# A change to a kernel

A Trainium2 kernel in raw Bass. Each change is traced through the code before it is run; then its result is given, and at the end why.

## The inputs

From the reference program:

~~~python
D_MODEL = 1024
BATCH = 1
SEQ = 256
DEPTH = 1
D_CONV = D_MODEL // 2
D_POOL = D_MODEL // 2
D_SC = D_MODEL // 2
CONV_A_K = 31
SC_K = 3
POOL_WINDOWS = (2, 4, 8, 16)
N_POOL_GROUPS = len(POOL_WINDOWS)
POOL_GROUP_DIM = D_POOL // N_POOL_GROUPS
POOL_OUT_DIM = D_MODEL // N_POOL_GROUPS
MAX_WINDOW = max(POOL_WINDOWS)
N_BRANCH = 3
PROJ_SPLITS = (D_CONV, 2 * D_CONV, 2 * D_CONV + D_POOL, 2 * D_CONV + D_POOL + D_SC,
               2 * D_CONV + D_POOL + 2 * D_SC, 2 * D_CONV + D_POOL + 3 * D_SC)
D_IN_PROJ = 2 * D_CONV + D_POOL + 3 * D_SC + N_BRANCH * D_MODEL
N_MEM = 256
XATTN_HEADS = 4
XATTN_HEAD_DIM = D_MODEL // XATTN_HEADS
MOE_GROUPS = 4
EXPERTS_PER_GROUP = 4
N_EXPERTS = MOE_GROUPS * EXPERTS_PER_GROUP
EXPERT_TOP_K = 2
D_EXPERT = D_MODEL // 4
EPS = 1e-6
GRID_W = 64
ATT_HEADS = 8
ATT_KV_HEADS = 2
ATT_HEAD_DIM = 64
ATT_Q_DIM = ATT_HEADS * ATT_HEAD_DIM
ATT_KV_DIM = ATT_KV_HEADS * ATT_HEAD_DIM
ATT_BLOCK = 128
ROPE_THETA = 10000.0
X_HEADS = 4
def setup_inputs(seed=0):
    out = dict(first_inputs(seed))
    for name, value in second_inputs(seed + 1).items():
        if name != "x":
            out[name + "_2"] = value
    return out
def setup_inputs(seed=0):
    import zlib
    import numpy as np
    out = dict(_drawn_inputs(seed))
    spreads = {}
    factors = {'pool_scale': 3.448,
     'norm_x_g': 8.0,
     'norm_mem_g': 3.503,
     'b_rg': 28.109,
     'b_re': 22.265,
     'q_norm_g_2': 8.0,
     'k_norm_g_2': 6.54,
     'conv_b_2': 3.912,
     'hg_lb_2': 2.778,
     'hg_out_norm_g_2': 3.006}
    for name, (base, spread) in spreads.items():
        noise = np.random.default_rng([zlib.crc32(name.encode()), seed]).standard_normal(out[name].shape)
        drawn = base * np.exp(spread * noise) if base else spread * noise
        out[name] = jnp.asarray(drawn.astype(out[name].dtype))
    for name, factor in factors.items():
        out[name] = (out[name] * factor).astype(out[name].dtype)
    return out
~~~

## The kernel

This version passes the check below. Parts that the changes do not touch are left out, as marked.

~~~python
from contextlib import ExitStack
import numpy as np
import concourse.bass as bass
from concourse import mybir
ALU = mybir.AluOpType
ACT = mybir.ActivationFunctionType
F32 = mybir.dt.float32
F32R = mybir.dt.float32r
BF16 = mybir.dt.bfloat16
I32 = mybir.dt.int32
AX_X = mybir.AxisListType.X
P = 128
T = 256
TT = T // P
D = 1024
DK = D // P
EPS = 1e-6
HW = 1024
RAW = 6
SPLIT = 4
UNITS = 4
EARLY = 2
SB = 3
STAT = 7
ACC = 4
# ... lines 26 to 30 left out
FF = 2816
FSTEPS = FF // 256
# ... lines 33 to 53 left out
C_FFN = C_XO2 + 4
CHUNKS = C_FFN + 3 * FSTEPS
HALVES = 2 * CHUNKS
# ... lines 57 to 59 left out
SPLIT_COUNT, SLOT, SLOT_BEFORE = [], [], []
# ... lines 61 to 76 left out
U_WO2 = U_GQA + QH + QH // 2 + sum(BETWEEN)
U_V2B = U_WO2 + 4
# ... lines 79 to 85 stand in the diff
    (1, 2), (1, 3), (2, 0), (3, 2), (2, 1), (2, 2), (2, 3), (3, 3)))
SLOTS = 5 * P
# ... lines 88 to 99 left out
    for _h in range(2):
        MOE_HALVES[down_half(_n) + _h] = (_p, 6 * _j + 4 + _h)
# ... lines 102 to 108 stand in the diff
    return sum(len(sum_tiles(x)) for x in range(k)) + i + 1
def roots(k):
    return k - sum(x < k for x in BY_COLUMNS)
def freed(n):
    return n - sum(u in ACT_UNITS for u in range(n))
# ... lines 114 to 132 left out
_at = 0
for _name, _n in (("slot", SLOTS), ("earlier", P), ("bias", 20), ("group", 4), ("base", 4), ("to_last", 4), ("row", 5)):
# ... lines 135 to 141 stand in the diff
            return ctx.enter_context(nc.sbuf_tensor(name, shape, dt))
        def sem(name):
            return ctx.enter_context(nc.semaphore(name))
        psum = ctx.enter_context(nc.psum_tensor("psum", [P, 8, 512], F32))
        raw = sb("raw", [P, RAW, HW])
        wh = sb("wh", [P, SPLIT, HW], F32R)
        wl = sb("wl", [P, SPLIT, HW], F32R)
        xT = sb("xT", [P, DK, T])
        sq_at = -(-nc.sbuf_base // 32) * 32
        sq = sb("sq", [P, DK, T])
        memn = sb("memn", [P, 2, DK, T])
        kT = sb("kT", [P, DK, T])
# ... lines 154 to 161 left out
        cden = sb("cden", [16, 2, T])
        zeros = sb("zeros", [P, P], BF16)
        eps = sb("eps", [P, 1])
        spare = sb("spare", [P, 3])
        nmax = sb("nmax", [P, 16, TT])
        negm = sb("negm", [P, 16, TT])
        ssum = sb("ssum", [P, 16, TT])
# ... lines 169 to 174 stand in the diff
        area_at = -(-nc.sbuf_base // 32) * 32
        sb("area", [P, WORK + 4 * PAIR])
# ... lines 177 to 188 left out
        act_h, act_l = (at(n, ACT_AT + i * 4 * T, [P, 2, 2, T], F32R) for i, n in enumerate(("act_h", "act_l")))
        router_h, router_l = (at(n, 10240 + i * DK * 20, [P, DK, 20], F32R) for i, n in enumerate(("router_h", "router_l")))
        def f32(ap):
            return ap.bitcast(F32)
# ... lines 193 to 198 left out
        ident = cn("ident")
# ... lines 200 to 304 left out
        asq2 = sq[:, 0:5, :]
        aqn = sq[:, 0:5, :]
        rtmp = sq[:, 5:7, :]
# ... lines 308 to 315 stand in the diff
        s_mem2 = sem("mem2_loaded")
        s_cst = sem("const_loaded")
# ... lines 318 to 320 left out
        hi_ready = sem("hi_ready")
        low_ready = sem("low_ready")
        half_done = sem("half_done")
# ... lines 324 to 326 left out
        unit_free = sem("unit_free")
# ... lines 328 to 331 left out
        cx_steps = sem("cx_steps")
        ones_set = sem("ones_set")
# ... lines 334 to 340 stand in the diff
        xg_made = sem("xg_made")
        xg_high = sem("xg_high")
# ... lines 343 to 406 left out
        sum_done = sem("sum_done")
# ... lines 408 to 433 left out
        dup_done = sem("dup_done")
        rcol_ready = sem("rcol_ready")
# ... lines 436 to 441 stand in the diff
        stored = sem("stored")
        block = ctx.enter_context(nc.Block())
        def split_count(c):
            return SPLIT_COUNT[c]
        PASS = 12
        PASS_LANDED = 16 * PASS // RAW
        assert PASS % RAW == 0 and PASS % SPLIT == 0
        class Splitter:
# ... lines 450 to 456 left out
            def skip_to(self, c):
                while c < HALVES and c in NATIVE:
                    c += 1
                self.next = c
        def two(ap):
# ... lines 462 to 469 stand in the diff
            return (4, 5, 7, 3)[i]
# ... lines 471 to 503 left out
        def _(sp):
            group_at = {}
            def load(c):
                if c in MOE_HALVES:
                    p, h = MOE_HALVES[c]
                    if p not in group_at:
                        sp.wait_ge(order_ready, 1)
# ... lines 511 to 516 left out
                sp.dma_start(raw[:, c % RAW, :], src).then_inc(landed[c % RAW], 16)
            for m in range(2):
                q = slice(4 * m, 4 * m + 4)
                sp.dma_start(xT[:, q, :], xt_in[:, q, :]).then_inc(s_x[m], 16)
            for c in range(RAW):
                load(c)
            for c in range(RAW, HALVES):
                b = c - RAW
                if b in NATIVE:
                    sp.wait_ge(half_done, b + 1)
# ... lines 527 to 535 stand in the diff
            units = UnitCount()
            def matmul(out, w, x, start, stop, **kw):
                return nc.tensor.matmul(out, w, x, start=start, stop=stop, **kw)
            def wait_raw(c):
                pe.wait_ge(landed[c % RAW], 16 * (c // RAW + 1))
            def wait_split(c):
                pe.wait_ge(low_ready, split_count(c))
            def free_bank(u):
                if u >= UNITS:
                    before = u - UNITS
                    pe.wait_ge(act_free if before in ACT_UNITS else unit_free, act_count(before) if before in ACT_UNITS else freed(before + 1))
            def three(out, a_h, a_l, b_h, b_l, start, stop, **kw):
                matmul(out, a_h, b_h, start, False, **kw)
                matmul(out, a_h, b_l, False, False, **kw)
                return matmul(out, a_l, b_h, False, stop, **kw)
# ... lines 551 to 563 left out
            def project(n, x):
                u = units.take()
                free_bank(u)
                for j in range(2):
                    c = 2 * n + j
                    wait_split(c)
                    columns(psum[:, u % UNITS, j * T:(j + 1) * T], SLOT[c], x).then_inc(half_done, 1)
            def project_rows(n, x):
                u = units.take()
                free_bank(u)
                for j in range(2):
                    c = 2 * n + j
                    wait_split(c)
                    for t in range(TT):
                        q = slice(t * P, (t + 1) * P)
                        for kk in range(DK // 2):
                            k = j * DK // 2 + kk
                            w = slice(kk * 256, (kk + 1) * 256)
                            last = three(psum[:, u % UNITS, t * 256:(t + 1) * 256], x[0][:, k, q], x[1][:, k, q],
                                         wh[:, SLOT[c], w], wl[:, SLOT[c], w], k == 0 and t == 0, k == DK - 1,
                                         skip_group_check=True)
# ... lines 585 to 627 left out
            def project_mix(n, first):
                u = units.take()
                free_bank(u)
                for j in range(2):
# ... lines 632 to 642 left out
                    last.then_inc(half_done, 1)
            def two_units(n, x, u0, wait_tile=None):
                def part(m, end=None):
# ... lines 646 to 648 left out
                    for i in range(4):
# ... lines 650 to 659 left out
                        if end == 4:
                            last.then_inc(half_done, 1)
                return part
            def stats(k, columns=False):
# ... lines 664 to 670 left out
                if columns:
                    for t in range(TT):
                        for c in tiles:
                            last = matmul(psum[:, STAT, T + t:T + t + 1], sq[:, c, t * P:(t + 1) * P],
                                          ones[:, 0:1], c == 0, c == tiles[-1])
                last.then_inc(stats_done, 1)
            def clear_sums(banks):
                pe.wait_ge(zeroed, 2)
                for b in banks:
# ... lines 680 to 686 stand in the diff
                        pe.wait_ge(sq_folded, folded(k, i))
                    elif c == 6:
                        if beside:
                            beside()
                        pe.wait_ge(sq_ready, 4 * k + 4)
                    for t in range(TT):
                        last = matmul(psum[:, b, T + t:T + t + 1], sq[:, c, t * P:(t + 1) * P], ones[:, 0:1],
                                      c == 0 and t == 0, c == 7, skip_group_check=True)
                last.then_inc(stats_done, 1)
                pe.wait_ge(cols_inverse, n + 1)
                for t in range(TT):
                    last = matmul(psum[:, b, t * P:(t + 1) * P], cols[:, 1, t:t + 1].to_broadcast([P, P]), ident,
                                  True, True)
                last.then_inc(rows_made, 1)
                if beside:
                    beside()
# ... lines 703 to 764 left out
            def project_native_rows(n, x):
                u = units.take()
                free_bank(u)
                for j in range(2):
                    c = 2 * n + j
                    wait_raw(c)
                    for t in range(TT):
                        for kk in range(DK // 2):
                            k = j * DK // 2 + kk
                            last = matmul(psum[:, u % UNITS, t * 256:(t + 1) * 256], x[:, k, t * P:(t + 1) * P],
                                          raw[:, c % RAW, kk * 256:(kk + 1) * 256], k == 0 and t == 0, k == DK - 1,
                                          skip_group_check=True)
# ... lines 777 to 969 left out
            def expert_down(n, fs):
# ... lines 971 to 975 left out
                for f in fs:
# ... lines 977 to 985 left out
                    last.then_inc(half_done, 1)
            def scatter(w):
                pe.wait_ge(y_split, max(w + 1, 3))
                for o in range(DK):
# ... lines 990 to 993 left out
                    if w == 4 and o % 2:
                        last.then_inc(sum_done, 1)
# ... lines 996 to 1011 left out
                    turn_hidden(FIRST_PASS[n] + 1)
# ... lines 1013 to 1034 stand in the diff
                        u = u0 + 2 * t + q
                        pe.wait_ge(unit_free, i * UNITS + freed(U_FFN) + u - UNITS + 1 - U_FFN)
                        for j in range(2):
                            c = c0 + 2 * q + j
                            pe.wait_ge(low_ready, i * per_pass + split_count(c))
                            columns(psum[:, u % UNITS, j * T:(j + 1) * T], SLOT[c], xg).then_inc(half_done, 1)
                    down(c0 + 4, t, i)
                passes = (count - 1) // 2
                with pe.Fori(0, passes) as i:
                    step(0, i)
                    step(1, i)
# ... lines 1046 to 1052 stand in the diff
            stats(5)
            project_rows(C_V2 + 1, yg)
# ... lines 1055 to 1083 left out
            columns(psum[:, uu % UNITS, 0:T], SLOT[c], xg).then_inc(half_done, 1)
            wait_split(c + 1)
            rows(lambda t: psum[:, uu % UNITS, T + t * P:T + (t + 1) * P],
                 SLOT[c + 1], xg).then_inc(half_done, 1)
# ... lines 1088 to 1131 left out
            def fill(i, tokens=(0, 1)):
# ... lines 1133 to 1144 left out
                else:
                    for t in tokens:
                        for kk in range(DK // 2):
                            k = j * DK // 2 + kk
                            last = matmul(psum[:, STAT, t * 256:(t + 1) * 256], x[:, k, t * P:(t + 1) * P],
                                          raw[:, c % RAW, kk * 256:(kk + 1) * 256], k == 0 and t == 0, k == DK - 1,
                                          skip_group_check=True)
# ... lines 1152 to 1193 left out
            pe.wait_ge(unit_free, freed(U_WIN2 + 14))
# ... lines 1195 to 1220 left out
            row_stats(9, lambda: clear_sums(range(3)))
            native_two(C_FFN, units.take(2))
            stats(10)
            clear_sums(range(3))
            pe.wait_ge(std_ready, roots(11))
# ... lines 1226 to 1233 stand in the diff
                return nc.scalar.activation(out, in_, f, **kw)
            act.dma_start(small[:], small_in).then_inc(s_small, 16)
            def squares(k, src, ready=None, base=0):
                for m in range(4):
                    square_part(k, m, src, ready, base)
            def square_part(k, m, src, ready=None, base=0):
                if k and m == 0:
                    act.wait_ge(stats_done, k)
                if ready is not None:
                    act.wait_ge(ready, base + m + 1)
                fn(sq[:, 2 * m:2 * m + 2, :], src[:, 2 * m:2 * m + 2, :], ACT.Square).then_inc(sq_ready, 1)
            def root(k, columns=False):
# ... lines 1246 to 1248 left out
                if columns:
                    fn(cols[:, 0, :], psum[:, STAT, T:T + TT], ACT.Sqrt, scale=1.0 / D, bias=eps[:])
# ... lines 1251 to 1257 stand in the diff
                    fn(cols[:, 0, 0:1], eps[:], ACT.Sqrt)
                fn(sq[:, 2 * m:2 * m + 2, :], bank, ACT.Square).then_inc(sq_ready, 1)
            def take_scaled(y, m, bank, gain_name, done):
                for j in range(2):
                    last = fn(y[:, 2 * m + j, :], bank[:, j, :], ACT.Copy, scale=sm(gain_name, 2 * m + j))
                last.then_inc(done, 1)
            def out_units(k, chunk, unit, gain_name, beyond):
                for m in range(4):
                    high.upto(min(2 * (chunk + m) + 5, 2 * chunk + 7) if m < 3 else beyond)
                    act.wait_ge(half_done, 2 * (chunk + m) + 2)
# ... lines 1268 to 1270 left out
            def next_input(n, k, name, base):
                for m in range(4):
                    q = slice(2 * m, 2 * m + 2)
                    act.wait_ge(x_new, base + m + 1)
                    if m:
                        for c in (2 * m, 2 * m + 1):
                            fn(xgf[:, c, :], xT[:, c, :], ACT.Copy, scale=sm(name, c)).then_inc(xg_made, 1)
# ... lines 1278 to 1280 left out
            def round_high(c, i):
                act.wait_ge(landed[c % RAW], i * PASS_LANDED + 16 * (c // RAW + 1))
                if SLOT_BEFORE[c] is not None:
                    act.wait_ge(half_done, i * PASS + (SLOT_BEFORE[c] + 1))
                nc.scalar.copy(wh[:, SLOT[c], :], raw[:, c % RAW, :]).then_inc(hi_ready, 1)
# ... lines 1286 to 1299 left out
            act.dma_start(const[:], const_in).then_inc(s_cst, 16)
            act.dma_start(memn[:, 0], memt_in).then_inc(s_mem, 16)
# ... lines 1302 to 1362 left out
            def exp(hh, scale):
# ... lines 1364 to 1366 left out
                for t in range(TT):
                    last = fn(probs[:, hh % 4, t, :], psum[:, 4 + hh % SB, t * T:(t + 1) * T], ACT.Exp,
                              scale=scale, bias=negm[:, hh, t:t + 1], accum_out=ssum[:, hh, t:t + 1])
# ... lines 1370 to 1423 left out
            def turn_high(t):
                act.wait_ge(x_turned, t + 1)
                for h in range(2):
                    fn(turn_h[:, t, h * 512:(h + 1) * 512], psum[:, turn_bank(t) + h, :], ACT.Copy,
                       scale=cols[:, 1, t:t + 1]).then_inc(turn_hi, 1)
# ... lines 1429 to 1444 left out
            def take_first(i):
                act.wait_ge(gathered, i + 1)
                out, got = first_view(i)
                nc.scalar.copy(out, got).then_inc(gather_act, 1)
            def take_other(j):
                act.wait_ge(gathered, others_gathered(j))
                out, got = other_view(j)
# ... lines 1452 to 1495 left out
            def loop_steps(first_chunk, count, step):
# ... lines 1497 to 1499 left out
                whole = passes if last < HALVES else passes - 1
# ... lines 1501 to 1559 left out
            def beside_attention(h):
# ... lines 1561 to 1566 left out
                elif h == 6:
                    for hp in range(2):
                        act.wait_ge(unit_free, freed(rec_unit + hp + 1))
                        fn(sq[:, 2 * hp:2 * hp + 2, :], mix2[:, 4 + 2 * hp:6 + 2 * hp, :], ACT.Square).then_inc(rec_sq, 1)
# ... lines 1571 to 1579 left out
            for m in range(2):
                after(C_WIN2 + 11 + m)
                place_k(m + 2)
                act.wait_ge(unit_free, freed(U_WIN2 + 22 + 3 * m + 1))
                fn(hgate[:, 2 * m:2 * m + 2, :], hgate[:, 2 * m:2 * m + 2, :], ACT.Silu).then_inc(hg_act, 1)
# ... lines 1585 to 1589 left out
            act.wait_ge(half_done, 2 * C_V2B + 2)
# ... lines 1591 to 1595 left out
            cross_first(12)
            after(C_Q2 + 3)
# ... lines 1598 to 1603 stand in the diff
                act.wait_ge(unit_free, i * 4 + freed(U_FFN + 2 * f + half + 1))
                for j in (2 * half, 2 * half + 1):
                    col = SMALL["ffn_w"] + 16 * f + 4 * j
                    fn(fconv[:, f % 2, j, :], upad2[:, f % 2, j, 1:T + 1], ACT.Identity,
                       scale=small[:, bass.ds(i * 32 + (col + 1), 1)],
                       bias=small[:, bass.ds(i * 32 + (col + 3), 1)]).then_inc(fcentre, 1)
            def ffn_silu(f, i):
                act.wait_ge(fconv_steps, i * 16 + (8 * f + 4))
                fn(fconv[:, f % 2, 0:2, :], fconv[:, f % 2, 0:2, :], ACT.Silu).then_inc(fsilu, 1)
# ... lines 1613 to 1616 left out
            def ffn_step(t, i):
                c0 = 2 * (C_FFN + 2 + 3 * t)
# ... lines 1619 to 1623 left out
                ffn_rounds(c0 + 8, i)
            after(C_FFN)
            ffn_centre(0, 0, 0)
            high.upto(2 * C_FFN + 7)
            ffn_centre(0, 1, 0)
# ... lines 1629 to 1645 stand in the diff
            nc.gpsimd.memset(apad[:, :, 0:CONV_K - 1], 0.0)
            nc.gpsimd.memset(upad[:, :, 0:PADW], 0.0)
            nc.gpsimd.memset(cpad[:, :, 0:C_K - 1], 0.0).then_inc(pads_zero, 1)
            added = [0]
            def pair(k, m):
                pool.wait_ge(sq_ready, 4 * k + m + 1)
                nc.gpsimd.tensor_tensor(sq[:, 2 * m, :], sq[:, 2 * m, :], sq[:, 2 * m + 1, :], ALU.add).then_inc(sq_folded, 1)
            def fold(k):
# ... lines 1654 to 1659 left out
                for m in range(1, n):
                    pool.wait_ge(sq_ready, 4 * k + m + 1)
                    nc.gpsimd.tensor_tensor(sq[:, 0:2, :], sq[:, 0:2, :], sq[:, 2 * m:2 * m + 2, :],
                                            ALU.add).then_inc(sq_added, 1)
                    added[0] += 1
                    pool.wait_ge(sq_added, added[0])
                nc.gpsimd.tensor_tensor(sq[:, 0, :], sq[:, 0, :], sq[:, 1, :], ALU.add).then_inc(sq_folded, 1)
# ... lines 1667 to 1670 left out
            steps = [0]
            def then(ins):
                ins.then_inc(gate_step, 1)
                steps[0] += 1
                pool.wait_ge(gate_step, steps[0])
# ... lines 1676 to 1681 left out
            then(nc.gpsimd.tensor_tensor(lprod[:, :, 0:8], lprod[:, :, 0:8], lprod[:, :, 8:16], ALU.add))
            nc.gpsimd.tensor_tensor(lsel[:], lprod[:, :, 0:4], lprod[:, :, 4:8], ALU.add).then_inc(lsel_ready, 1)
            pool.wait_ge(den_ready, 1)
            then(nc.gpsimd.tensor_tensor(w1[:], gval[:], den[:], ALU.mult))
            then(nc.gpsimd.tensor_tensor(w2[:], w1[:], ed[:], ALU.mult))
            b4 = lambda ap: ap.to_broadcast([P, TT, 4])
# ... lines 1688 to 1694 stand in the diff
            units = UnitCount()
            v = nc.vector
            upd = [0]
            links = [0]
            def link(ins):
                ins.then_inc(chain, 1)
                links[0] += 1
                dve.wait_ge(chain, links[0])
            def tt(out, a, b, op):
                return v.tensor_tensor(out, a, b, op)
            def subtract(c, i):
                dve.wait_ge(hi_ready, i * PASS + split_count(c))
                tt(wl[:, SLOT[c], :], raw[:, c % RAW, :], f32(wh[:, SLOT[c], :]), ALU.subtract).then_inc(low_ready, 1)
            rest = Splitter(subtract)
            def full(n):
                rest.upto(2 * n + 3)
                dve.wait_ge(half_done, 2 * n + 2)
# ... lines 1712 to 1719 left out
            def recip(k):
                dve.wait_ge(std_ready, roots(k) + 1)
                v.reciprocal(rstd[:, k % 4, :], std[:]).then_inc(rstd_ready, 1)
            def gain(name, m, also=None):
# ... lines 1724 to 1794 left out
            def convolve(count):
                for _ in range(count):
# ... lines 1797 to 1800 left out
                    else:
                        dve.wait_ge(conv_a, done[0] - 3)
                        ins = v.scalar_tensor_tensor(aacc[:, c, :], x, sm("conv_w", 4 * j + c), aacc[:, c, :],
# ... lines 1804 to 2016 left out
            count = psum[:, STAT, 8:12]
# ... lines 2018 to 2045 left out
            def take_first(i):
                dve.wait_ge(gathered, i + 1)
                out, got = first_view(i)
                v.tensor_copy(out, got).then_inc(gather_dve, 1)
            def take_other(j):
                dve.wait_ge(gathered, others_gathered(j))
                out, got = other_view(j)
                v.tensor_copy(out, got).then_inc(gather_dve, 1)
# ... lines 2054 to 2063 left out
            tt(dm[:], m2[:], m1[:], ALU.subtract).then_inc(dm_ready, 1)
# ... lines 2065 to 2071 left out
            link(v.tensor_reduce(gsm[:], gexp[:], AX_X, ALU.add))
            link(v.reciprocal(gval[:], gsm[:]))
            dve.wait_ge(route_exp, 2)
            link(v.tensor_scalar(den[:], ed[:], 1.0, None, ALU.add))
            v.reciprocal(den[:], den[:]).then_inc(den_ready, 1)
            in_loop = [0, 0, 0]
            def link_free(ins):
# ... lines 2079 to 2088 stand in the diff
                   f32(hid_h[:, q % 4]), ALU.subtract).then_inc(hid_split, 1)
            def sum_low(p):
# ... lines 2091 to 2117 left out
                        last = v.tensor_scalar(back[:, w, :], psum[:, 4, 0:T], mc("row", 1, w), None, ALU.is_equal)
# ... lines 2119 to 2127 left out
            def loop_steps(first_chunk, count, one, ahead):
                passes = (count - 1) // 2
                assert rest.next == 2 * (first_chunk + 2) + ahead, (rest.next, first_chunk)
                last = 2 * (first_chunk + 2 + 3 * (count - 1)) + 3
# ... lines 2132 to 2141 stand in the diff
                dve.wait_ge(sum_done, m + 1)
                q = xT[:, 2 * m:2 * m + 2, :]
                tt(q, psum[:, ACC + m, :].rearrange("p (j t) -> p j t", j=2), q, ALU.add).then_inc(x_new, 1)
# ... lines 2145 to 2149 left out
            for m in range(4):
# ... lines 2151 to 2153 left out
                last.then_inc(x_new, 1)
                upd[0] += 1
                dve.wait_ge(x_new, upd[0])
# ... lines 2157 to 2164 left out
            v.reciprocal(cols[:, 1, :], cols[:, 0, :]).then_inc(rcol_ready, 1)
# ... lines 2166 to 2200 left out
            for n, j0 in enumerate((0, 2, 4)):
# ... lines 2202 to 2204 left out
                row = psum[:, u % UNITS, 0:w * T].rearrange("p (a t) -> p a t", a=w)
# ... lines 2206 to 2209 left out
            for n, j0 in enumerate((0, 2, 4)):
# ... lines 2211 to 2214 left out
                row = psum[:, u % UNITS, 0:w * T].rearrange("p (a t) -> p a t", a=w)
# ... lines 2216 to 2256 left out
            def collect(i):
                if i:
                    dve.wait_ge(unit_free, freed(collected[0]))
                for hp in range(2):
                    dve.wait_ge(level_done, 2 * i + hp + 1)
                    u = units.take()
                    got = psum[:, u % UNITS, :].rearrange("p (h c t) -> p h c t", h=2, c=2)
# ... lines 2264 to 2281 left out
            def beside_attention(h):
# ... lines 2283 to 2294 left out
                if h == 6:
                    rest.upto(2 * C_WO2 + 1)
                    dve.wait_ge(hg_act, 2)
                    dve.wait_ge(unit_free, freed(units.n))
# ... lines 2299 to 2302 left out
                    v.reciprocal(cden[0:4, 1, :], cden[0:4, 0, :]).then_inc(rec_rstd, 1)
# ... lines 2304 to 2307 left out
                if h == 7:
                    for hp in range(2):
# ... lines 2310 to 2314 left out
                        dve.wait_ge(unit_free, freed(u + 1))
                        p = slice(4 + 2 * hp, 6 + 2 * hp)
                        link(v.tensor_copy(yh[:, p, :], q))
                        tt(yl[:, p, :], q, f32(yh[:, p, :]), ALU.subtract).then_inc(rec_ready, 1)
# ... lines 2319 to 2332 left out
            collect(3)
            later()
# ... lines 2335 to 2341 stand in the diff
                    q = slice(2 * m, 2 * m + 2)
                    dve.wait_ge(xg_high, 4 * n + m + 1)
                    tt(xl[:, q, :], xgf[:, q, :], f32(xh[:, q, :]), ALU.subtract).then_inc(xg_ready, 2)
                dve.wait_ge(rows_made, n + 1)
                for m in range(4):
                    q = slice(2 * m, 2 * m + 2)
                    dve.wait_ge(taken, first + m)
                    if name and m == 0:
                        for c in range(2):
                            link(tt(y[:, c, :], y[:, c, :], row, ALU.mult))
                            link(tt(xT[:, c, :], xT[:, c, :], y[:, c, :], ALU.add))
                            v.tensor_scalar(xgf[:, c, :], xT[:, c, :], sm(name, c), None, ALU.mult).then_inc(xg_made, 1)
                        v.nop().then_inc(x_new, 1)
                    else:
                        link(tt(y[:, q, :], y[:, q, :], two(row), ALU.mult))
                        tt(xT[:, q, :], xT[:, q, :], y[:, q, :], ALU.add).then_inc(x_new, 1)
                    upd[0] += 1
                    if name and m:
                        low(m - 1)
                        if weights and m < 3:
                            rest.upto(2 * weights + m + 1)
                v.nop().then_inc(rstd_ready, 1)
                if name:
                    low(3)
# ... lines 2366 to 2387 left out
            def side_taps(f, half, i):
                n = 8 * f + 4 * half
                for tap in (0, 2):
                    for j in (2 * half, 2 * half + 1):
# ... lines 2392 to 2396 left out
                        v.scalar_tensor_tensor(fconv[:, f % 2, j, :], upad2[:, f % 2, j, tap:tap + T], w,
                                               fconv[:, f % 2, j, :], ALU.mult, ALU.add).then_inc(fconv_steps, 1)
                        n += 1
            def ffn_pad(f, half, c, i):
                u = U_FFN + 2 * f + half
                dve.wait_ge(half_done, i * PASS + (c + 2))
                tt(upad2[:, f % 2, 2 * half:2 * half + 2, 1:T + 1], unit_view(u), two(rstd[:, 2, :]),
                   ALU.mult).then_inc(unit_free, 1)
                dve.wait_ge(unit_free, i * 4 + freed(u + 1))
# ... lines 2406 to 2412 stand in the diff
                        subtract(c, i)
            c0 = 2 * C_FFN
            rest.upto(c0 + 3)
            ffn_pad(0, 0, c0, 0)
            rest.upto(c0 + 5)
            side_taps(0, 0, 0)
            ffn_pad(0, 1, c0 + 2, 0)
# ... lines 2420 to 2422 left out
            def ffn_step(t, i):
                c0 = 2 * (C_FFN + 2 + 3 * t)
# ... lines 2425 to 2428 left out
                ffn_pad(f, 1, c0 + 2, i)
                ffn_subtract(c0 + 6, i)
                side_taps(f, 1, i)
                ffn_hidden(f, i)
                ffn_subtract(c0 + 8, i)
# ... lines 2434 to 2440 stand in the diff
    t = np.arange(T)
    def put(name, a, at=0):
        c[:a.shape[0], CONST[name] + at:CONST[name] + at + a.shape[1]] = a
    put("ident", np.eye(P))
    for i, w in enumerate(POOL_W):
        put("rcnt", np.broadcast_to(np.float32(1) / np.minimum(t[:PADW] + 1, w).astype(np.float32), (P, PADW)), PADW * i)
# ... lines 2447 to 2470 left out
def _stream(a):
# ... lines 2472 to 2476 left out
    def units(at, w, order, c0=0, cut=halves):
# ... lines 2478 to 2499 left out
    def steps(first, at, count, gate, up, down):
        for e in range(count):
            g = first if e == 0 else at + 2 + 3 * (e - 1)
            s[g], s[g + 1] = gate(e), up(e)
            s[at + 3 * count - 1 if e == count - 1 else at + 3 * e + 4] = down(e).reshape(2, P, D)
    flat = s.reshape(HALVES, P, HW)
    for e in range(EXPERTS):
        both = np.concatenate([a["w_e_gate"][0, e], a["w_e_up"][0, e]], axis=1)
# ... lines 2508 to 2513 left out
def _small(a):
# ... lines 2515 to 2529 left out
    for f in range(FSTEPS):
        for i in range(4):
            c0 = FF * (i // 2) + 256 * f + P * (i % 2)
# ... lines 2533 to 2551 left out
def kernel(**inputs):
# ... lines 2553 to 2557 left out
    arrays = {
        "stream": _stream(a),
# ... lines 2560 to 2562 left out
        "small": _small(a),
        "const": const,
# ... lines 2565 to 2575 stand in the diff
~~~

## The check

Each version is built for the chip and then run in the instruction-level simulator with its race detector on. The run must end, and the outputs must be finite and agree with the reference within bounds. A version can fail by a data race, a semaphore race, a deadlock, NaN or inf, wrong values, a read of memory that it has not written, or a refusal by the build. The simulator fills memory that was never written with NaN and refuses most reads of bytes that still belong to an earlier tile.

## Change 1, to the kernel above

~~~diff
--- before.py
+++ after.py
@@ -79,7 +79,7 @@
 U_ATT2 = U_V2B + 1 + 4
 U_XO2 = U_ATT2 + 8
 U_FFN = U_XO2 + 4
-BY_COLUMNS = (7, 9, 11)
+BY_COLUMNS = (7, 9)
 ACT_UNITS = frozenset((*range(3, 8), *range(10, 31), 43, U_K2, *range(U_WO2, U_V2B + 1), *range(U_XO2, U_FFN)))
 EXPERT_ORDER = tuple((p, j) for p, j in (
     (0, 0), (0, 1), (0, 2), (3, 0), (0, 3), (1, 0), (1, 1), (3, 1),
@@ -102,7 +102,7 @@
 assert sorted(MOE_HALVES) == list(range(2 * C_MOE, 2 * C_V2))
 def act_count(u):
     return sum(x in ACT_UNITS for x in range(u + 1))
-SUM_TILES = {0: (0, 2, 4, 6), 4: (0, 6), 5: (0, 2, 4, 6), 11: (0, 2, 4)}
+SUM_TILES = {0: (0, 2, 4, 6), 4: (0, 6), 5: (0, 2, 4, 6)}
 def sum_tiles(k):
     return SUM_TILES.get(k, (0,))
 def folded(k, i=0):
@@ -135,7 +135,7 @@
     MOE[_name] = _at
     _at += _n
 NMOE = _at
-def build(nc, stream, xt_in, memt_in, mem2t_in, small_in, const_in, mask_in, router_in, moe_in, out_t):
+def build(nc, stream, xt_in, memt_in, mem2t_in, small_in, const_in, mask_in, router_in, moe_in, gain_in, out_rows):
     ctx = ExitStack()
     with ctx:
         def sb(name, shape, dt=F32):
@@ -169,6 +169,7 @@
         rsum = sb("rsum", [P, 16, TT])
         cols = sb("cols", [P, 2, TT])
         lbt = sb("lbt", [P, 8, 8])
+        token = sb("token", [P, 5, TT])
         WORK = 12800
         ACT_AT = 8192
         PAIR = DK * T
@@ -308,8 +309,10 @@
         r = Region(0)
         upad2 = r(2, 4, T + 2)
         fconv = r(2, 4, T)
-        yF = r(DK, T)
+        y_rows = r(TT, D)
         assert r.at <= ACT_AT
+        gain_rows = kT[:].rearrange("p k t -> p (k t)")[:, 0:D]
+        sq_flat = sq[:].rearrange("p k t -> p (k t)")
         s_small = sem("small_loaded")
         s_x = [sem(f"x_loaded{m}") for m in range(2)]
         s_mem = sem("mem_loaded")
@@ -334,7 +337,12 @@
         zeroed = sem("zeroed")
         xg_ready = sem("xg_ready")
         x_new = sem("x_new")
-        y_scaled = sem("y_scaled")
+        gain_loaded = sem("gain_loaded")
+        x_rows = sem("x_rows")
+        token_sq = sem("token_sq")
+        token_bias = sem("token_bias")
+        token_root = sem("token_root")
+        out_ready = sem("out_ready")
         cols_root = sem("cols_root")
         cols_inverse = sem("cols_inverse")
         rows_made = sem("rows_made")
@@ -436,6 +444,7 @@
         fcentre = sem("fconv_centre_taps")
         fconv_steps = sem("fconv_side_taps")
         fsilu = sem("fsilu")
+        fact_high = sem("fact_high")
         fact_ready = sem("fact_ready")
         loop_chain = sem("dve_loop_chain")
         chain = sem("dve_chain")
@@ -462,8 +471,6 @@
             return ap.unsqueeze(1).to_broadcast([P, 2, T])
         def unit_view(u):
             return psum[:, u % UNITS, :].rearrange("p (j t) -> p j t", j=2)
-        def stat_bank(k):
-            return 0 if k == 11 else STAT
         def turn_bank(t):
             return (4, 2)[t]
         def first_bank(i):
@@ -527,9 +534,11 @@
                 else:
                     sp.wait_ge(low_ready, split_count(b))
                 load(c)
-            for m in range(4):
-                sp.wait_ge(x_new, 4 * 6 + m + 1)
-                sp.dma_start(out_t[:, 2 * m:2 * m + 2, :], xT[:, 2 * m:2 * m + 2, :]).then_inc(stored, 16)
+            for t in range(TT):
+                for h in range(2):
+                    half = slice(512 * h, 512 * (h + 1))
+                    sp.wait_ge(out_ready, 2 * t + h + 1)
+                    sp.dma_start(out_rows[:, t, half], y_rows[:, t, half]).then_inc(stored, 16)
             sp.wait_ge(stored, 64)
         @block.tensor
         def _(pe):
@@ -680,7 +689,7 @@
                     matmul(psum[:, ACC + b, :], zeros[:], zeros[:, 0:1].to_broadcast([P, 512]), True, True)
             def row_stats(k, beside=None):
                 n = BY_COLUMNS.index(k)
-                b = stat_bank(k)
+                b = STAT
                 pe.wait_ge(rstd_ready, k)
                 for i, c in enumerate((*sum_tiles(k), 6, 7)):
                     if c < 6:
@@ -1013,22 +1022,54 @@
             expert_down(EXPERTS - 1, (0, 1))
             for w in range(5):
                 scatter(w)
-            def steps(first_chunk, count, ready, per_pass):
+            def steps(first_chunk, count, per_pass):
                 u0 = units.n
-                def down(c0, t, i, final=False):
-                    pe.wait_ge(ready, i * 2 + (t + 1))
+                def product(a, t, k, tok, w, c, half):
+                    return matmul(psum[:, ACC + 2 * tok + half, :], a[:, t % 2, k, tok * P:(tok + 1) * P],
+                                  w[:, SLOT[c], half * 512:(half + 1) * 512], False, False, skip_group_check=True)
+                def down(c0, t, i):
+                    pe.wait_ge(fact_high, i * 2 + (t + 1))
                     for k in range(2):
-                        c = c0 + k
-                        pe.wait_ge(low_ready, i * per_pass + split_count(c))
-                        for o in range(DK):
-                            w = slice(o * P, (o + 1) * P)
-                            last = three(psum[:, ACC + o // 2, (o % 2) * T:(o % 2 + 1) * T],
-                                         wh[:, SLOT[c], w], wl[:, SLOT[c], w],
-                                         act_h[:, t % 2, k, :], act_l[:, t % 2, k, :], False, k == 1,
-                                         skip_group_check=True)
-                            if final and k == 1 and o % 2 and o < DK - 1:
-                                last.then_inc(sum_done, 1)
+                        pe.wait_ge(hi_ready, i * per_pass + split_count(c0 + k))
+                        for tok in range(TT):
+                            for half in range(2):
+                                product(act_h, t, k, tok, wh, c0 + k, half)
+                    pe.wait_ge(fact_ready, i * 2 + (t + 1))
+                    for k in range(2):
+                        for tok in range(TT):
+                            for half in range(2):
+                                product(act_l, t, k, tok, wh, c0 + k, half)
+                    for k in range(2):
+                        pe.wait_ge(low_ready, i * per_pass + split_count(c0 + k))
+                        for tok in range(TT):
+                            for half in range(2):
+                                last = product(act_h, t, k, tok, wl, c0 + k, half)
                         last.then_inc(half_done, 1)
+                def down_last(c0, t):
+                    pe.wait_ge(low_ready, split_count(c0 + 1))
+                    pe.wait_ge(fact_high, t + 1)
+                    for half in range(2):
+                        for w in (wh, wl):
+                            for k in range(2):
+                                product(act_h, t, k, 0, w, c0 + k, half)
+                    pe.wait_ge(fact_ready, t + 1)
+                    for half in range(2):
+                        for k in range(2):
+                            last = product(act_l, t, k, 0, wh, c0 + k, half)
+                        last.then_inc(sum_done, 1)
+                    for half in range(2):
+                        for a, w in ((act_h, wh), (act_h, wl), (act_l, wh)):
+                            for k in range(2):
+                                last = product(a, t, k, 1, w, c0 + k, half)
+                        last.then_inc(sum_done, 1)
+                def turn_residual():
+                    pe.wait_ge(x_new, 4 * 6)
+                    pe.wait_ge(unit_free, freed(U_FFN + 2 * count))
+                    for t in range(TT):
+                        for k in range(DK):
+                            last = nc.tensor.transpose(psum[:, 2 * t + k // 4, (k % 4) * P:(k % 4 + 1) * P],
+                                                       xT[:, k, t * P:(t + 1) * P], ident)
+                        last.then_inc(x_rows, 1)
                 def step(t, i):
                     c0 = 2 * (first_chunk + 2 + 3 * t)
                     for q in range(2):
@@ -1046,7 +1087,8 @@
                 for t in range(2 * passes, count - 1):
                     step(t, 0)
                 units.take(2 * (count - 1))
-                down(2 * (first_chunk + 3 * count - 1), count - 1, 0, final=True)
+                turn_residual()
+                down_last(2 * (first_chunk + 3 * count - 1), count - 1)
             pe.wait_ge(mem_split, 2)
             project_rows(C_V2, yg)
             pe.wait_ge(x_new, 12)
@@ -1226,8 +1268,7 @@
             clear_sums((3,))
             pe.wait_ge(act_free, act_count(U_FFN - 1))
             pe.wait_ge(xg_ready, DK * 6)
-            steps(C_FFN, FSTEPS, fact_ready, PASS)
-            row_stats(11)
+            steps(C_FFN, FSTEPS, PASS)
         @block.scalar
         def _(act):
             def fn(out, in_, f, **kw):
@@ -1251,7 +1292,7 @@
                 fn(std[:], psum[:, STAT, 0:T], ACT.Sqrt, scale=1.0 / D, bias=eps[:]).then_inc(std_ready, 1)
             def root_columns(k):
                 act.wait_ge(stats_done, k + 1)
-                fn(cols[:, 0, :], psum[:, stat_bank(k), T:T + TT], ACT.Sqrt, scale=1.0 / D, bias=eps[:]).then_inc(cols_root, 1)
+                fn(cols[:, 0, :], psum[:, STAT, T:T + TT], ACT.Sqrt, scale=1.0 / D, bias=eps[:]).then_inc(cols_root, 1)
             def square_bank(k, m, bank):
                 if m == 0:
                     act.wait_ge(stats_done, k)
@@ -1598,6 +1639,7 @@
             cross_rest(12, turn_units(U_ATT2, 4, 1))
             out_units(9, C_XO2, U_XO2, "post_x_g", 2 * C_XO2 + 7)
             next_input(1, 10, "pre_ffn_g", 20)
+            act.dma_start(gain_rows, gain_in).then_inc(gain_loaded, 16)
             after(C_FFN)
             root(10)
             def ffn_centre(f, half, i):
@@ -1629,17 +1671,17 @@
             ffn_silu(0, 0)
             after(C_FFN + 1)
             loop_steps(C_FFN, FSTEPS, ffn_step)
-            sums = [psum[:, ACC + m, :].rearrange("p (j t) -> p j t", j=2) for m in range(4)]
-            for m in range(4):
-                if m < 3:
+            fn(spare[:, 0:1], eps[:], ACT.Sqrt)
+            for t in range(TT):
+                for h in range(2):
+                    m = 2 * t + h
                     act.wait_ge(sum_done, 4 + m + 1)
-                else:
-                    act.wait_ge(half_done, HALVES)
-                square_bank(11, m, sums[m])
-            for m in range(4):
-                take_scaled(yF, m, sums[m], "post_ffn_g", y_scaled)
-                if m == 0:
-                    root_columns(11)
+                    fn(sq_flat[:, 512 * m:512 * (m + 1)], psum[:, ACC + m, :], ACT.Square,
+                       accum_out=token[:, h, t:t + 1]).then_inc(token_sq, 1)
+                act.wait_ge(token_sq, 2 * t + 2)
+                act.wait_ge(token_bias, t + 1)
+                fn(token[:, 3, t:t + 1], token[:, 1, t:t + 1], ACT.Sqrt, scale=1.0 / D,
+                   bias=token[:, 2, t:t + 1]).then_inc(token_root, 1)
         @block.gpsimd
         def _(pool):
             nc.gpsimd.memset(ones, 1.0).then_inc(ones_set, 1)
@@ -1688,7 +1730,7 @@
             nc.gpsimd.tensor_tensor(g4a[:], oh1[:], b4(w1[:]), ALU.mult)
             then(nc.gpsimd.tensor_tensor(g4b[:], oh2[:], b4(w2[:]), ALU.mult))
             nc.gpsimd.tensor_tensor(g4a[:], g4a[:], g4b[:], ALU.add).then_inc(gates_ready, 1)
-            for k in range(5, 12):
+            for k in range(5, 11):
                 fold(k)
         @block.vector
         def _(dve):
@@ -2079,10 +2121,11 @@
                 ins.then_inc(loop_chain, 1)
                 in_loop[0] += 1
                 dve.wait_ge(loop_chain, in_loop[1] + in_loop[0])
-            def hidden(b, gate, up, ready):
+            def hidden(f, gate, up, i):
                 link_free(tt(up, gate, up, ALU.mult))
-                link_free(v.tensor_copy(act_h[:, b], up))
-                tt(act_l[:, b], up, f32(act_h[:, b]), ALU.subtract).then_inc(ready, 1)
+                v.tensor_copy(act_h[:, f % 2], up).then_inc(fact_high, 1)
+                dve.wait_ge(fact_high, i * 2 + (f + 1))
+                tt(act_l[:, f % 2], up, f32(act_h[:, f % 2]), ALU.subtract).then_inc(fact_ready, 1)
             def hidden_low(q):
                 dve.wait_ge(hid_hi, q + 1)
                 tt(hid_l[:, q % 4], psum[:, 6 + q % 2, 0:T].rearrange("p (f s) -> p f s", f=2),
@@ -2132,10 +2175,10 @@
                 whole = passes if last < HALVES else passes - 1
                 before = in_loop[0]
                 with dve.Fori(0, whole) as i:
-                    in_loop[1] = i * 4
+                    in_loop[1] = i * 2
                     one(0, i)
                     one(1, i)
-                in_loop[0], in_loop[1] = before + 4 * whole, 0
+                in_loop[0], in_loop[1] = before + 2 * whole, 0
                 rest.skip_to(2 * (first_chunk + 2) + ahead + PASS * whole)
                 return whole
             for m in range(4):
@@ -2335,7 +2378,7 @@
             split_mix(1)
             def post(k, y, taken, first, name=None, weights=None):
                 n = BY_COLUMNS.index(k)
-                row = psum[:, stat_bank(k), 0:T]
+                row = psum[:, STAT, 0:T]
                 dve.wait_ge(cols_root, n + 1)
                 v.reciprocal(cols[:, 1, :], cols[:, 0, :]).then_inc(cols_inverse, 1)
                 def low(m):
@@ -2406,7 +2449,7 @@
             def ffn_hidden(f, i):
                 dve.wait_ge(fconv_steps, i * 16 + (8 * f + 8))
                 dve.wait_ge(fsilu, i * 2 + (f + 1))
-                hidden(f % 2, fconv[:, f % 2, 0:2, :], fconv[:, f % 2, 2:4, :], fact_ready)
+                hidden(f, fconv[:, f % 2, 0:2, :], fconv[:, f % 2, 2:4, :], i)
             def ffn_subtract(first, i):
                 for c in (first, first + 1):
                     if c < HALVES:
@@ -2434,7 +2477,24 @@
             whole = loop_steps(C_FFN, FSTEPS, ffn_step, 4)
             for t in range(2 * whole, FSTEPS - 1):
                 ffn_step(t, 0)
-            post(11, yF, y_scaled, 1)
+            dve.wait_ge(gain_loaded, 16)
+            for t in range(TT):
+                for h in range(2):
+                    half = slice(512 * h, 512 * (h + 1))
+                    dve.wait_ge(sum_done, 4 + 2 * t + h + 1)
+                    last = tt(y_rows[:, t, half], psum[:, ACC + 2 * t + h, :], gain_rows[:, half], ALU.mult)
+                    if h == 0:
+                        dve.wait_ge(token_sq, 2 * t + 1)
+                        v.tensor_scalar(token[:, 2, t:t + 1], token[:, 0, t:t + 1], 1.0 / D, EPS, ALU.mult, ALU.add
+                                        ).then_inc(token_bias, 1)
+                link(last)
+                dve.wait_ge(token_root, t + 1)
+                link(v.reciprocal(token[:, 4, t:t + 1], token[:, 3, t:t + 1]))
+                dve.wait_ge(x_rows, t + 1)
+                for h in range(2):
+                    half = slice(512 * h, 512 * (h + 1))
+                    v.scalar_tensor_tensor(y_rows[:, t, half], y_rows[:, t, half], token[:, 4, t:t + 1],
+                                           psum[:, 2 * t + h, :], ALU.mult, ALU.add).then_inc(out_ready, 1)
 def _constants():
     c = np.zeros((P, NCONST), np.float32)
     p = np.arange(P)
@@ -2565,11 +2625,12 @@
         "mask": mask,
         "router": np.ascontiguousarray(router.reshape(DK, P, 20).transpose(1, 0, 2)),
         "moe": _moe_constants(a),
+        "gain": np.ascontiguousarray(np.broadcast_to(a["post_ffn_g_2"].reshape(1, D), (P, D))),
     }
     nc = _bacc.Bacc("TRN2", target_bir_lowering=False, num_devices=1)
     args = [nc.dram_tensor(k + "_in", x.shape, mybir.dt.from_np(x.dtype), kind="ExternalInput").ap() for k, x in arrays.items()]
-    out = nc.dram_tensor("out_t", (P, DK, T), F32, kind="ExternalOutput").ap()
+    out = nc.dram_tensor("out_rows", (P, TT, D), F32, kind="ExternalOutput").ap()
     build(nc, *args, out)
     r = _run(nc, [{k + "_in": x for k, x in arrays.items()}], core_ids=[0])
-    got = r.results[0]["out_t"]
-    return np.ascontiguousarray(got.transpose(1, 0, 2).reshape(D, T).T)[None]
+    got = r.results[0]["out_rows"]
+    return np.ascontiguousarray(got.transpose(1, 0, 2).reshape(T, D))[None]
~~~

### Trace

**Step 1. Inventory, in diff order.**
- `BY_COLUMNS` and `SUM_TILES` lose 11.
- `build` takes `gain_in` and `out_rows`; `token` is added, [P,5,2] fp32, 40 bytes per partition.
- `yF` becomes `y_rows`; `gain_rows` aliases the first 1024 words of `kT`; `sq_flat` views `sq`.
- Semaphores: `y_scaled` goes; `gain_loaded`, `x_rows`, `token_sq`, `token_bias`, `token_root`, `out_ready`, `fact_high` come. `stat_bank` goes.
- SP stores four `y_rows` halves on `out_ready`.
- PE: `down` is turned to token rows; `down_last` and `turn_residual` are new; `row_stats(11)` goes.
- ACT: the gain DMA, a spare Sqrt, squares with `accum_out`, and a root per token.
- Pool folds 5 to 10. DVE: `hidden` signals `fact_high`, the loop chain count is 2, and the tail is new.
- Host: the gain array and the output reshape.

**Step 2. Removal of 11.** `roots(11)` is 11 minus the members below 11. That was 7 and 9 before and is 7 and 9 now, so 9 both times. Pool's last fold is 10, which matches the last `stats(10)`. The waits `y_scaled`, `cols_root` and `rows_made` for 11 leave together with their increments. `stat_bank(7)` and `stat_bank(9)` were both `STAT`.

**Step 3. Shape of the down product.** `act_h[:, t%2, k, tok*P:...]` is [128 hidden, 128 tokens], stationary. `w[:, SLOT[c], half*512:...]` is [128 hidden, 512], moving. `_stream` stores `down(e).reshape(2, P, D)`, so half-chunk k holds hidden rows k*128 onward and all 1024 features. The result is [token, 512 features], one full bank, `ACC + 2*tok + half` = 4..7. The three products hh, lh, hl stay, each over k = 0, 1. The start flags are False. `clear_sums(range(3))` and `clear_sums((3,))` write all 512 columns of banks 4..7 first with start True, so the bits are set and the data is 0. No stop flag is ever given; the Trainium skill's PSUM page says `last_mm` has no observable effect.

**Step 4. Can the reordered waits block?** FSTEPS = 11, so passes = 5, t = 0..9 are loop steps, and t = 10 is `down_last`. `down` now needs `hi_ready` for c0+4 and c0+5 before it signals either half. Rounding c0+5 needs `half_done` of its slot's previous user, and with `SPLIT = 4` that is about c0+1, the gate/up stage that PE completes earlier in the step. The loop enters with four halves ahead (`rest.next == 2*(first_chunk+2)+ahead`), and the printed subtract pairs are c0+6 and c0+8, whose predecessors are c0+2 and c0+4. Pair c0+4 precedes them. Only c0+8 waits on down's first half, and down needs nothing of c0+8. No cycle appears in the printed lines; ACT's own order is partly left out.

**Step 5. Slot release.** `half_done` for c0+4 is raised on the last hl product with k = 0. Its wh uses (hh and lh) were issued earlier, and matmuls finish in program order, so the release is sound. In `down_last` nothing raises `half_done`; the only wait on `half_done, HALVES` is deleted, and SP waits only up to half HALVES-7.

**Step 6. `act_h` and `fact_high`.** `tensor_copy(act_h[:, f%2], up).then_inc(fact_high, 1)`, then DVE waits i*2+f+1. First f = 0: 1. In the loop, i = 2 with f = 1 gives 6, the sixth hidden. Last f = 10: 11. PE waits i*2+t+1, and `down_last` waits 11. Overwriting buffer f%2 needs down(f-2) finished. `ffn_pad(f, 1, c0+2, i)` waits for `half_done` of a gate/up half that PE issues after down(f-2). This closes it.

**Step 7. Loop chain.** One `link_free` per `hidden`, two per pass: `in_loop[1] = i*2` and `before + 2*whole` agree. The read of `act_h` after the copy is covered by the `fact_high` wait. A different caller of `hidden` would have needed a new signature; none is printed.

**Step 8. `turn_residual`.** `x_new` 24 is the old base `4*6`, reached after the post of 9. `unit_free` waits for freed(U_FFN+22), which covers all 22 FFN units, so DVE has left banks 0..3. The transposes write bank 2t+k//4, columns (k%4)*128: fp32 in, fp32 out. Nothing writes `xT` later. DVE reads bank 2t+h only after `x_rows` t+1, while PE may write banks 2, 3 or 4..7, never the bank being read.

**Step 9. `sum_done`.** Scatter gives 4. `down_last` adds token 0 half 0, token 0 half 1, token 1 half 0, token 1 half 1: 5, 6, 7, 8. ACT waits 4+m+1 and DVE waits 4+2t+h+1, the same values. In token 0 both hh and hl products of each half precede its last lh. Each increment follows all six products of its bank.

**Step 10. Two readers of one bank.** ACT's Square and DVE's multiply both read `psum[:, ACC + 2*t + h]` after the same `sum_done`, and no line orders them. As a data race this is read against read, and the bytes are not changed by either. The PSUM page, however, counts ScalarE and VectorE reads of one bank and quadrant as a collision on silicon. Whether the simulator's detector counts two reads is not shown. This stays open as the main risk.

**Step 11. Token statistics.** ACT writes token 0 and 1 through `accum_out`. DVE waits `token_sq` 2t+1, then writes token 2 = sum/D + EPS. ACT waits `token_sq` 2t+2 and `token_bias` t+1, and forms sqrt(token1/D + token2), the full mean plus EPS. DVE waits `token_root` and links the reciprocal before using it. `link(last)` sits on the h = 1 multiply with nothing between, so the in-place read is ordered. Legality: `scalar_tensor_tensor` has one PSUM tensor input, and so does the multiply.

**Step 12. Aliases.** `sq_flat` is written by ACT after `root(10)` waited for the statistics of 10, whose PE reads followed Pool's fold. `y_rows` has 2048 words, as `yF` had; 2064+2048+2048 = 6160, below 8192. `gain_rows` is filled after ACT has passed `out_units(9)`, so `half_done` covers all of XO2, beyond the last cross-attention reads of `kT` by PE; DVE waits 16. Other FFN-time uses of `kT` are not printed.

**Step 13. Output.** `out_ready` gives 4 increments, SP waits 1..4, and stored is 64. `got.transpose(1,0,2).reshape(T,D)` makes token t*128+p. y·gain·rstd + x equals the norm plus residual. `gain` is last in `arrays`, matching `gain_in`.

**Step 14. Weighing.** Counts, shapes, aliases and arithmetic close. The riskiest new access is the shared read of banks 4..7 in step 10: its bytes are final by `last.then_inc(sum_done, 1)` and neither reader writes them, so no value can differ in a byte-wise check. A bank-conflict check on reads would turn this into B. The forecast is a pass, with that reservation.

Verdict before the run: it passes the check (chance of passing: 71 in 100).

### Result

The version failed with a data race.

~~~text
PsumBankConflict: PSUM bank conflict (core 0): Activation READ(psum) and the earlier DVE READ(psum) both use PSUM bank 4, partitions 0-31, and nothing orders them: the earlier instruction is DVE instruction #1107 and engine Activation is only synchronized with DVE instructions through #1106.
Prior Instruction I-11049 : DVE TensorTensor wait:S[sum_done]>=5 out=[dt.float32@work_49_set+4112:[[12800, 128], [1, 512]]] in=[dt.float32@psum_set+2048:[[4096, 128], [1, 512]], dt.float32@kT_set:[[2048, 128], [1, 512]]] op=AluOpType.mult 
Current Instruction I-8747 : ACT Activation wait:S[sum_done]>=5 out=[dt.float32@sq_set:[[2048, 128], [1, 512]], dt.float32@token_set:[[10, 128], [1, 1]]] in=[dt.float32@psum_set+2048:[[4096, 128], [1, 512]], 0, 1, 0] func=ActivationFunctionType.Square  update:S[token_sq]++1
~~~

## Trying a fix

Step 10 found this fault: ACT's Square (I-8747) and DVE's gain multiply (I-11049) both start on `sum_done` 5 in bank 4, and Activation knows DVE only through #1106, not #1107. The repair orders each bank's pair: DVE waits for that Square's `token_sq`.

~~~diff
--- before.py
+++ after.py
@@ -2483,7 +2483,7 @@
                     half = slice(512 * h, 512 * (h + 1))
                     dve.wait_ge(sum_done, 4 + 2 * t + h + 1)
+                    dve.wait_ge(token_sq, 2 * t + h + 1)
                     last = tt(y_rows[:, t, half], psum[:, ACC + 2 * t + h, :], gain_rows[:, half], ALU.mult)
                     if h == 0:
-                        dve.wait_ge(token_sq, 2 * t + 1)
                         v.tensor_scalar(token[:, 2, t:t + 1], token[:, 0, t:t + 1], 1.0 / D, EPS, ALU.mult, ALU.add
                                         ).then_inc(token_bias, 1)
~~~

`token_sq` reaches 2t+h+1 when the Square of bank `ACC + 2 * t + h` completes, so all four shared banks are read by ACT first. No cycle arises: ACT issues both Squares of a token before it waits for `token_bias`, and the bias still follows `token_sq` 2t+1. The remaining risk is a fault later in the tail, among the residual transposes, root or stores, that the first stop hid. Chance of passing: 87 in 100.

The patched version passed the check.

The run confirms that ordering each multiply behind the Square of its bank satisfies the whole check (not run on a chip). The patch cures the fault and keeps the token-row tail. It gives up the overlap of the two reads of one bank. The wait on `sum_done` that it keeps adds no order, because each Square already waited for the same count. No run tested a single bank's wait alone.

## Why change 1 failed

The rule is the one on the Trainium skill's PSUM page: two engines may not access one bank and quadrant at once, and two reads count. Before the change ACT alone read the four sums, in `square_bank` and `take_scaled`, and DVE took `yF` from SBUF after `y_scaled`. On a chip, where the reads overlap, the page gives `PSUM_COLLISION`, status 1004 and mostly wrong data for the colliding readers.

The trace in hindsight. Step 10 found the right pair and noted that no line orders it, then left it open because "whether the simulator's detector counts two reads is not shown". Step 14 turned that into a pass with "no value can differ in a byte-wise check", which assumed a byte-wise detector. The result shows that the check counts a bank conflict between reads.

The page that step 10 cited, together with the equal waits on `sum_done`, already showed a fault on the chip before the run and spoke for forecasting a failure.

Step 1 listed parts of the removed tail, such as `y_scaled` and `yF`, but no step asked what had kept the two engines apart there. Asking it would have shown that the change moved DVE's read onto the banks themselves.

The counts in steps 9 and 12 hold on recounting: `sum_done` 5 to 8, and 2064 + 2048 + 2048 = 6160. The patched version passed, so no second fault stood behind the first in this check.

To carry over. When a change lets ScalarE and VectorE both take a matmul result straight from PSUM, look for waits that put one engine's read of that bank and quadrant after the other's, directly or through another engine: a shared wait on the producer leaves the two reads unordered, and read against read in one bank and quadrant is a conflict.
